# A change to a kernel

A Trainium2 kernel in raw Bass. Each change is traced through the code before it is run; then its result is given, and at the end why.

## The inputs

From the reference program:

~~~python
D_MODEL = 1024
BATCH = 1
SEQ = 2048
DEPTH = 1
CHUNK = 64
HEAD_DIM = 64
A_HEADS = 8
A_WIDTH = A_HEADS * HEAD_DIM
LEFT_CHUNKS = 8
BAND = (LEFT_CHUNKS + 1) * CHUNK
MAX_REL = 128
B_HEADS = 4
B_QK_DIM = HEAD_DIM
B_V_DIM = 2 * HEAD_DIM
B_WIDTH = B_HEADS * B_V_DIM
MIX_WIDTH = A_WIDTH + B_WIDTH
IN_WIDTH = 3 * A_WIDTH + 2 * (B_HEADS * 2 * B_QK_DIM) + B_WIDTH
ROPE_THETA = 500000.0
ROPE_DIM = B_QK_DIM // 4
Q_BLOCK = 128
N_EXPERTS = 32
TOP_K = 4
D_EXPERT = D_MODEL
SWIGLU_LIMIT = 7.0
SWIGLU_ALPHA = 1.702
EPS = 1e-6
NEG_INF = -1e30
N_MOD = 6
kernel_name = "hybrid_chunked_diffattn_moe_block"
_drawn_inputs = setup_inputs
def setup_inputs(seed: int = 0) -> dict:
    key = jax.random.key(seed)
    ks = jax.random.split(key, 24)
    f32 = jnp.float32
    nrm = lambda k, shp, sc: jax.random.normal(k, shp, f32) * sc
    x = nrm(ks[0], (BATCH, SEQ, D_MODEL), 1.0)
    c = nrm(ks[1], (BATCH, D_MODEL), 1.0)
    offset = jax.random.randint(ks[2], (BATCH, 1), 0, SEQ, dtype=jnp.int32)
    positions = (jnp.arange(SEQ, dtype=jnp.int32)[None, :] + offset).astype(jnp.int32)
    return {
        "x": x,
        "c": c,
        "positions": positions,
        "w_ada": nrm(ks[3], (DEPTH, D_MODEL, N_MOD * D_MODEL), 0.5 * D_MODEL ** -0.5),
        "b_ada": nrm(ks[4], (DEPTH, N_MOD * D_MODEL), 0.02),
        "g_mix_norm": 1.0 + nrm(ks[5], (DEPTH, D_MODEL), 0.02),
        "w_in": nrm(ks[6], (DEPTH, D_MODEL, IN_WIDTH), D_MODEL ** -0.5),
        "rel_bias": nrm(ks[7], (DEPTH, A_HEADS, 2 * MAX_REL + 1), 0.5),
        "lambda_q1": nrm(ks[8], (DEPTH, B_QK_DIM), 0.1),
        "lambda_k1": nrm(ks[9], (DEPTH, B_QK_DIM), 0.1),
        "lambda_q2": nrm(ks[10], (DEPTH, B_QK_DIM), 0.1),
        "lambda_k2": nrm(ks[11], (DEPTH, B_QK_DIM), 0.1),
        "g_subln": 1.0 + nrm(ks[12], (DEPTH, B_V_DIM), 0.02),
        "w_out": nrm(ks[13], (DEPTH, MIX_WIDTH, D_MODEL), MIX_WIDTH ** -0.5),
        "g_ffn_norm": 1.0 + nrm(ks[14], (DEPTH, D_MODEL), 0.02),
        "w_router": nrm(ks[15], (DEPTH, D_MODEL, N_EXPERTS), D_MODEL ** -0.5),
        "b_router": nrm(ks[16], (DEPTH, N_EXPERTS), 0.01),
        "w_gate_up": nrm(ks[17], (DEPTH, N_EXPERTS, D_MODEL, 2 * D_EXPERT), D_MODEL ** -0.5),
        "b_gate_up": nrm(ks[18], (DEPTH, N_EXPERTS, 2 * D_EXPERT), 0.02),
        "w_down": nrm(ks[19], (DEPTH, N_EXPERTS, D_EXPERT, D_MODEL), D_EXPERT ** -0.5),
        "b_down": nrm(ks[20], (DEPTH, N_EXPERTS, D_MODEL), 0.02),
        "g_final": 1.0 + nrm(ks[21], (D_MODEL,), 0.02),
    }
def setup_inputs(seed=0):
    import zlib
    import numpy as np
    out = dict(_drawn_inputs(seed))
    spreads = {}
    factors = {'g_mix_norm': 8.0,
     'rel_bias': 3.832,
     'lambda_q1': 4.527,
     'lambda_k1': 8.0,
     'lambda_q2': 200.0,
     'g_subln': 21.577,
     'g_ffn_norm': 3.436,
     'b_router': 4.693,
     'b_gate_up': 8.0,
     'b_down': 39.611,
     'g_final': 20.142,
     'lambda_k2': 3.482}
    for name, (base, spread) in spreads.items():
        noise = np.random.default_rng([zlib.crc32(name.encode()), seed]).standard_normal(out[name].shape)
        drawn = base * np.exp(spread * noise) if base else spread * noise
        out[name] = __import__('jax').numpy.asarray(drawn.astype(out[name].dtype))
    for name, factor in factors.items():
        out[name] = (out[name] * factor).astype(out[name].dtype)
    return out
~~~

## The kernel

This version passes the check below. Parts that the changes do not touch are left out, as marked.

~~~python
from contextlib import ExitStack
import numpy as np
import concourse.bass as bass
from concourse import mybir
P = 128
D = 1024
KT = D // P
SEQ = 2048
NT = SEQ // P
NG4 = SEQ // 512
NMOD = 6
HD = 64
# ... lines 13 to 18 left out
BAND_T = 5
BAND = BAND_T * P
MAX_REL = 128
RELW = 2 * MAX_REL + 1
# ... lines 23 to 30 stand in the diff
NEG = -1e30
LAM0 = 0.8 - 0.6
ROPE_HALF = 8
SCALE = HD ** -0.5
F32 = mybir.dt.float32
F32R = mybir.dt.float32r
I32 = mybir.dt.int32
# ... lines 38 to 41 left out
class Chain:
    def __init__(self, eng, sem, base=0):
        self.eng, self.sem, self.base, self.n = eng, sem, base, 0
# ... lines 45 to 48 left out
    def link(self, ins):
        self.add(ins)
        self.eng.wait_ge(self.sem, self.base + self.n)
def hold(eng, started, *waits):
    values = [(s, v if isinstance(v, int) else eng.to_reg(v)) for s, v in waits]
    eng.wait_ge(started, 1)
    for s, v in values:
        eng.wait_ge(s, v)
def build_program(nc, io):
    with ExitStack() as top:
        persistent = top
        def sb(ctx, name, shape, dt=F32):
            return ctx.enter_context(nc.sbuf_tensor(name, shape, dt))
        taken = []
        def sem(name):
            taken.append(nc.alloc_semaphore(name=name))
            return taken[-1]
        bank = [top.enter_context(nc.psum_tensor(f"bank{i}", [P, 512], F32)) for i in range(8)]
        ident = sb(persistent, "ident", [P, P])
        loaded = sem("constants_loaded")
        mod_d, o_d, acc_d, h2_d, list_d, toe_d = (
# ... lines 70 to 74 left out
        table = sb(persistent, "tile_table", [1, 128], I32)
# ... lines 76 to 86 left out
def stage1(nc, io, sb, sem, bank, ident, loaded, mod_d, toe_d, hT, cosT, sinT, rot):
    NCH = NMOD * D // 512
    with ExitStack() as ctx:
# ... lines 90 to 108 left out
        kh = sb(ctx, "kh", [P, SEQ])
# ... lines 110 to 126 left out
        xt_mm = sem("x_transposed")
# ... lines 128 to 133 left out
        pch = sem("stage1_pool_chain")
        toe_out = sem("toeplitz_stored")
        bias_out = sem("bias_tiles_stored")
        with nc.Block() as block:
            @block.sync
            def _(sp):
# ... lines 140 to 159 left out
            def _(pe):
                pe.wait_ge(c_rdy, 1)
                for n in range(NCH):
# ... lines 163 to 165 left out
                    for k in range(KT):
                        mm = pe.matmul(bank[n % 2][0:1, :], cact[:, k:k + 1], wada[:, n % 2, k, :],
                                       start=(k == 0), stop=(k == KT - 1))
                    mm.then_inc(m_mm, 1)
                    if n < 4:
                        pe.wait_ge(m_add, n + 1)
                        for j in range(4):
                            mm = pe.matmul(bank[2][:, 4 * n + j:4 * n + j + 1],
# ... lines 174 to 298 left out
def stage2(nc, io, sb, sem, bank, ident, o_d, toe_d, hT, cosT, sinT, rot):
    with ExitStack() as ctx:
# ... lines 301 to 308 left out
        PT = sb(ctx, "PT", [P, 4, 512])
# ... lines 310 to 321 left out
        go = sem("stage2_go")
        sconst = sem("stage2_constants")
        lamch, lam_dots, lam_exp = sem("lambda_chain"), sem("lambda_dots"), sem("lambda_exponentials")
        for group in ("A", "B"):
# ... lines 326 to 427 left out
            with nc.Block() as block:
# ... lines 429 to 548 left out
                def _(pool):
# ... lines 550 to 560 left out
                def _(dve):
# ... lines 562 to 574 left out
                    with dve.Fori(0, UNITS) as u:
                        ch = Chain(dve, s["dch"], u * PER)
                        for n in range(8):
                            cols = slice(n % 4 * 512, (n % 4 + 1) * 512)
                            raw, tmp = PT[:, n % 2, :], PT[:, 2 + n % 2, :]
# ... lines 580 to 591 left out
                        for step in range(NT + 1):
                            if step < NT:
# ... lines 594 to 598 left out
                                for c in range(2):
                                    for j, (kt, n) in enumerate(pieces):
# ... lines 601 to 608 left out
                                        cs = (kt - k0) * P
# ... lines 610 to 645 left out
def half(t):
# ... lines 647 to 650 left out
def stage3(nc, io, sb, sem, bank, ident, mod_d, o_d, acc_d, h2_d, list_d, table):
    with ExitStack() as ctx:
# ... lines 653 to 664 left out
        sq = sb(ctx, "sq3", [P, D])
# ... lines 666 to 672 left out
        iota = sb(ctx, "iota_e", [P, NE])
# ... lines 674 to 680 left out
        ex = sb(ctx, "ex", [P, 2, TOPK])
        es = sb(ctx, "es", [P, 2])
        oh = sb(ctx, "oh", [P, 2, TOPK, NE])
        M = sb(ctx, "M", [P, 2, NE])
        macc = sb(ctx, "macc", [P, NE])
        base = sb(ctx, "base", [P, 2, NE])
        ohs = sb(ctx, "ohs", [P, TOPK, NE])
# ... lines 688 to 696 stand in the diff
            "go", "constants_in", "weights_in", "oT_product", "oT_copied", "mix_product",
            "x1_ready", "squares_summed", "h2_ready", "h2T_product", "h2T_copied", "logits_product",
            "logits_copied", "exponentials", "max_negated", "onehots_ready", "ranks_product", "counts_added",
            "slots_ready", "pads_ready", "pool_chain", "prefilled",
# ... lines 701 to 703 left out
        o_in, x_in, acc_out, h2_out, scat = (
            [sem(f"s3_{n}{i}") for i in range(2)] for n in ("o_in", "x_in", "acc_stored", "h2_stored", "scattered"))
        NEARLY, NF, NM, NB = 7, 4, 5, 6
        with nc.Block() as block:
            @block.sync
            def _(sp):
                sp.dma_start(wout[:, :, :], io["w_out"].rearrange("(k p) n -> p k n", p=P)).then_inc(win, 16)
                for dst, src in ((gtm, mod_d[:, 2 * D:3 * D]), (sh2, mod_d[:, 3 * D:4 * D]),
                                 (g2s, mod_d[:, 4 * D:5 * D]), (g2, io["g_ffn_norm"])):
                    sp.dma_start(dst[:, :], src.broadcast_to([P, D])).then_inc(cin, 16)
                sp.dma_start(gsub[:, :], io["g_subln"].broadcast_to([P, P])).then_inc(cin, 16)
                sp.dma_start(br[:, :], io["b_router"].broadcast_to([P, NE])).then_inc(cin, 16)
                sp.dma_start(iota[:, :], io["iota_e"].broadcast_to([P, NE])).then_inc(cin, 16)
                sp.dma_start(eoff[:, :], io["expert_offset"].broadcast_to([P, NE])).then_inc(cin, 16)
                sp.dma_start(tri[:, :], io["tri"]).then_inc(cin, 16)
# ... lines 719 to 729 left out
            def _(pe):
                pe.wait_ge(cin, 176)
                pe.wait_ge(ini, 3)
                def step(t, b, early, front, middle, back):
                    if front:
                        pe.wait_ge(o_in[b], 16 * half(t - b) + 16)
                        pe.wait_ge(on_ok, B_HEADS * (t + 1))
                        for h in range(2):
                            wait(pe, oT_ev, 2 * t - 1 + h)
                            for j in range(4):
                                k = 4 * h + j
                                mm = pe.transpose(bank[h][:, j * P:(j + 1) * P], ot[:, b, k * P:(k + 1) * P],
# ... lines 742 to 745 left out
                        for h in range(2):
                            wait(pe, x1_ok, 2 * t - 1 + h)
                            for k in range(KT):
                                mm = pe.matmul(bank[2 + h][:, :], oT[:, b, k, :], wout[:, k, h * 512:(h + 1) * 512],
                                               start=(k == 0), stop=(k == KT - 1))
                            mm.then_inc(mix_mm, 1)
                    if middle:
                        c, tm = 1 - b, t - 1
                        pe.wait_ge(h2_ok, tm + 1)
                        for h in range(2):
                            wait(pe, hT_ev, 2 * tm - 1 + h)
                            for j in range(4):
                                k = 4 * h + j
                                mm = pe.transpose(bank[4 + h][:, j * P:(j + 1) * P], h2[:, c, k * P:(k + 1) * P],
# ... lines 760 to 763 left out
                        for k in range(KT):
                            mm = pe.matmul(bank[6][:, 0:NE], h2T[:, c, k, :], wr[:, k, :],
# ... lines 766 to 778 left out
            def _(act):
                def step(t, b, early, front, middle, back):
# ... lines 781 to 789 left out
                    if front:
                        act.wait_ge(x1_ok, 2 * t + 2)
                        wait(act, h2_ok, t)
                        act.activation(sq[:, :], xt[:, b, :], ACT.Square, accum_out=st[:, 0:1]).then_inc(sq_ok, 1)
                        act.wait_ge(ms_ok, t + 1)
                        act.activation(st[:, 2:3], st[:, 1:2], ACT.Sqrt).then_inc(rt_ok, 1)
                    if middle:
                        c, tm = 1 - b, t - 1
                        for h in range(2):
                            act.wait_ge(hT_mm, 2 * tm + 1 + h)
                            wait(act, lg_mm, tm - 1)
                            act.activation(h2T[:, c, 4 * h:4 * h + 4, :].rearrange("p a b -> p (a b)"),
                                           bank[4 + h][:, :], ACT.Copy).then_inc(hT_ev, 1)
                        act.wait_ge(nv_ok, tm + 1)
                        act.activation(ex[:, c, :], v8[:, c, 0:TOPK], ACT.Exp, bias=nv[:, c:c + 1],
                                       accum_out=es[:, c:c + 1]).then_inc(ex_ok, 1)
                pipelined(act, step)
            @block.gpsimd
            def _(pool):
# ... lines 809 to 822 stand in the diff
                        hold(pool, go, (x1_ok, 2 * t + 2))
                        pool.dma_start(acc_d[bass.ds(t * P, P), :], xt[:, b, :]).then_inc(acc_out[b], 16)
                        hold(pool, go, (h2_ok, t + 1))
                        pool.dma_start(h2_d[bass.ds(t * P, P), :], h2[:, b, :]).then_inc(h2_out[b], 16)
                    if back:
                        tb = t - 2
                        hold(pool, go, (slot_ok, tb + 1))
                        for k in range(TOPK):
# ... lines 831 to 834 left out
                for b in range(2):
                    pool.wait_ge(acc_out[b], 8 * NT)
                    pool.wait_ge(h2_out[b], 8 * NT)
                    pool.wait_ge(scat[b], 8 * NT * TOPK)
            @block.vector
            def _(dve):
                dve.wait_ge(cin, 176)
                dve.memset(ones[:, :], 1.0).then_inc(ini, 1)
                dve.memset(macc[:, :], 0.0).then_inc(ini, 1)
                dve.sem_inc(macc_ok, 1)
                dve.tensor_scalar(g2s[:, :], g2s[:, :], 1.0, None, ALU.add).then_inc(ini, 1)
                dve.wait_ge(ini, 3)
                dve.tensor_tensor(g2[:, :], g2[:, :], g2s[:, :], ALU.mult).then_inc(ini, 1)
                dve.tensor_scalar(gsub[:, :], gsub[:, :], 1.0 - LAM0, None, ALU.mult).then_inc(ini, 1)
                dve.wait_ge(ini, 5)
                dve.wait_ge(pref, 48)
                def step(t, b, early, front, middle, back):
                    if early:
                        ch = Chain(dve, che1, (t + 1) * NEARLY)
                        c = 1 - b
                        dve.wait_ge(o_in[c], 16 * half(t + 1 - c) + 16)
                        heads = ot[:, c, AW:D].rearrange("p (h d) -> p h d", h=B_HEADS)
                        ch.link(dve.tensor_scalar(osq[:, 0, :, :], heads, -2.0 ** 100, 2.0 ** 100, ALU.max, ALU.min))
                        ch.link(dve.scalar_tensor_tensor(osq[:, 1, :, :], osq[:, 0, :, :], 2.0 ** -80,
                                                         osq[:, 0, :, :], ALU.mult, ALU.mult))
                        ch.link(dve.tensor_reduce(hs[:, 0, :], osq[:, 1, :, :], AX, ALU.add))
                        ch.link(dve.tensor_scalar(hs[:, 3, :], hs[:, 0, :], 2.0 ** 48, 2.0 ** -40, ALU.is_le, ALU.mult))
# ... lines 862 to 866 left out
                        for h in range(B_HEADS):
                            dve.scalar_tensor_tensor(heads[:, h, :], heads[:, h, :], hs[:, 4, h:h + 1], gsub[:, :],
                                                     ALU.mult, ALU.mult).then_inc(on_ok, 1)
                        assert ch.n == NEARLY
                    if front:
                        ch = Chain(dve, chf, t * NF)
                        dve.wait_ge(x_in[b], 16 * half(t - b) + 16)
                        for h in range(2):
                            cs = slice(h * 512, (h + 1) * 512)
# ... lines 876 to 908 left out
                    if back:
                        tb = t - 2
                        ch = Chain(dve, chb, tb * NB)
                        wait(dve, scat[b], 16 * TOPK * half(tb - b))
# ... lines 913 to 915 left out
                        ch.link(dve.tensor_tensor(base[:, b, :], bank[7][:, 0:NE], eoff[:, :], ALU.add))
                        ch.link(dve.tensor_scalar(tokc[:, :], tokc[:, :], float(P), None, ALU.add))
                        dve.tensor_tensor(macc[:, :], macc[:, :], M[:, b, :], ALU.add).then_inc(macc_ok, 1)
                        for k in range(TOPK):
                            ch.link(dve.tensor_tensor_reduce(ohs[:, k, :], oh[:, b, k, :], base[:, b, :], 1.0, 0.0,
                                                             ALU.mult, ALU.add, slotf[:, b, k:k + 1]))
                        dve.tensor_copy(slot[:, b, :], slotf[:, b, :]).then_inc(slot_ok, 1)
                        assert ch.n == NB
# ... lines 924 to 1142 stand in the diff
    with ExitStack() as ctx:
        xf = sb(ctx, "xf", [P, R, D])
        yf = sb(ctx, "yf", [P, R, D])
        sq = sb(ctx, "sq5", [P, D])
# ... lines 1147 to 1151 left out
        cin, ss_ok, f_ok, vch, ms_ok, rt_ok = (sem(f"s5_{n}") for n in (
            "gain_in", "squares_summed", "result_ready", "vector_chain", "mean_square", "root"))
        x_in, f_out = ([sem(f"s5_{n}{i}") for i in range(R)] for n in ("rows_in", "result_stored"))
        with nc.Block() as block:
            @block.sync
            def _(sp):
                sp.dma_start(gf[:, :], io["g_final"].broadcast_to([P, D])).then_inc(cin, 16)
                with sp.Fori(0, NT // R) as i:
                    for j in range(R):
                        sp.wait_ge(f_ok, R * i)
                        sp.dma_start(xf[:, j, :], acc_d[bass.ds((i * R + j) * P, P), :]).then_inc(x_in[j], 16)
            @block.scalar
            def _(act):
# ... lines 1165 to 1172 left out
            def _(dve):
# ... lines 1174 to 1186 left out
            def _(pool):
# ... lines 1188 to 1194 left out
def shape_constants():
# ... lines 1196 to 1198 left out
    for base in (0, HD):
        for f in range(ROPE_HALF):
            lo, hi = base + f, base + ROPE_HALF + f
# ... lines 1202 to 1211 left out
def kernel(**inputs):
# ... lines 1213 to 1215 left out
    arrays = {
        "x": g["x"][0],
        "c_col": np.ascontiguousarray(g["c"].reshape(KT, P).T),
        "g_mix_col": np.ascontiguousarray(g["g_mix_norm"].reshape(KT, P).T),
        "positions": g["positions"],
        "w_ada": g["w_ada"][0], "b_ada": g["b_ada"],
        "w_in": g["w_in"][0],
        "rel_rev": np.ascontiguousarray(g["rel_bias"][0, :, ::-1]),
        "lambdas": np.concatenate([g["lambda_q1"], g["lambda_k1"], g["lambda_q2"], g["lambda_k2"]]),
        "g_subln": g["g_subln"],
# ... lines 1226 to 1232 stand in the diff
    }
    nc = _bacc.Bacc("TRN2", target_bir_lowering=False, num_devices=1)
    io = {n: nc.dram_tensor(f"in_{n}", a.shape, mybir.dt.from_np(a.dtype), kind="ExternalInput").ap()
          for n, a in arrays.items()}
    for n, shape in (("mod_scratch", (1, NMOD * D)), ("o_scratch", (SEQ, D)), ("acc_scratch", (ROWS, D)),
                     ("h2_scratch", (ROWS, D)), ("list_scratch", (NE * CAP, 2)), ("toe_scratch", (A_HEADS, TOE)),
                     ("bias_scratch", (A_HEADS, P, TOE))):
        io[n] = nc.dram_tensor(n, shape, F32, kind="Internal").ap()
    io["out"] = nc.dram_tensor("out_0", (SEQ, D), F32, kind="ExternalOutput").ap()
# ... lines 1242 to 1244 left out
~~~

## The check

Each version is built for the chip and then run in the instruction-level simulator with its race detector on. The run must end, and the outputs must be finite and agree with the reference within bounds. A version can fail by a data race, a semaphore race, a deadlock, NaN or inf, wrong values, a read of memory that it has not written, or a refusal by the build. The simulator fills memory that was never written with NaN and refuses most reads of bytes that still belong to an earlier tile.

## Change 1, to the kernel above

~~~diff
--- before.py
+++ after.py
@@ -23,8 +23,10 @@
 TOE = BAND + P - 1
 NE = 32
 TOPK = 4
-CAP = SEQ
-ROWS = SEQ + P
+TOK = 320
+CAP = -(-SEQ // TOK) * TOK + TOK
+PADS = CAP * NE // P
+ROWS = SEQ + PADS
 ALPHA = 1.702
 LIMIT = 7.0
 EPS = 1e-6
@@ -688,9 +690,8 @@
         slotf = sb(ctx, "slotf", [P, 2, TOPK])
         slot = sb(ctx, "slot", [P, 2, TOPK], I32)
         pay = sb(ctx, "pay", [P, 2, TOPK, 2])
-        padl = sb(ctx, "padl", [P, CAP * NE // P, 2])
+        padl = sb(ctx, "padl", [P, PADS, 2])
         cnt = sb(ctx, "cnt", [P, 4, NE])
-        cnti = sb(ctx, "cnti", [P, NE], I32)
         (go, cin, win, oT_mm, oT_ev, mix_mm, x1_ok, sq_ok, h2_ok, hT_mm, hT_ev, lg_mm, lg_ok,
          ex_ok, nv_ok, oh_ok, rk_mm, macc_ok, slot_ok, pads, pch, pref, ini, chf, chm,
          chb, che, cmm, tab_ok, on_ok, ms_ok, rt_ok, oms_ok, ort_ok, che1) = (sem(f"s3_{n}") for n in (
@@ -809,14 +810,14 @@
                 ch = Chain(pool, pch)
                 padi = padl[:, :, :].bitcast(I32)
                 ch.link(pool.memset(padl[:, :, :], 0.0))
-                pool.iota(padi[:, :, 0].rearrange("p (a b) -> p a b", b=P), [[0, CAP * NE // P // P], [1, P]],
-                          base=SEQ, channel_multiplier=0).then_inc(pads, 1)
+                pool.iota(padi[:, :, 0], [[1, PADS]], base=SEQ, channel_multiplier=0).then_inc(pads, 1)
                 ch.link(pool.memset(sq[:, :], 0.0))
-                pool.dma_start(acc_d[SEQ:ROWS, :], sq[:, :]).then_inc(pref, 16)
-                pool.dma_start(h2_d[SEQ:ROWS, :], sq[:, :]).then_inc(pref, 16)
+                for dst in (acc_d, h2_d):
+                    for i in range(PADS // P):
+                        pool.dma_start(dst[SEQ + i * P:SEQ + (i + 1) * P, :], sq[:, :]).then_inc(pref, 16)
                 pool.wait_ge(pads, 1)
                 pool.dma_start(list_d.rearrange("(p a) b -> p a b", p=P), padl[:, :, :]).then_inc(pref, 16)
-                pool.wait_ge(pref, 48)
+                pool.wait_ge(pref, 16 * (1 + 2 * PADS // P))
                 pool.sem_inc(go, 1)
                 def step(t, b, early, front, middle, back):
                     if front:
@@ -924,219 +925,296 @@
                 pipelined(dve, step)
                 ch = Chain(dve, che)
                 dve.wait_ge(cmm, 1)
-                ch.link(dve.tensor_scalar(cnt[:, 0, :], bank[7][:, 0:NE], float(P - 1), None, ALU.add))
-                ch.link(dve.tensor_copy(cnti[:, :], cnt[:, 0, :]))
-                ch.link(dve.tensor_scalar(cnti[:, :], cnti[:, :], 7, None, ALU.arith_shift_right))
-                ch.link(dve.tensor_copy(cnt[:, 1, :], cnti[:, :]))
-                ch.link(dve.tensor_scalar(cnt[:, 1, :], cnt[:, 1, :], 1.0, None, ALU.max))
+                ch.link(dve.tensor_copy(cnt[:, 0, :], bank[7][:, 0:NE]))
+                ch.link(dve.memset(cnt[:, 1, :], 1.0))
+                for j in range(1, CAP // TOK):
+                    ch.link(dve.scalar_tensor_tensor(cnt[:, 1, :], cnt[:, 0, :], float(j * TOK), cnt[:, 1, :],
+                                                     ALU.is_gt, ALU.add))
                 ch.link(dve.tensor_tensor_scan(cnt[:, 2, :], ones[:, 0:NE], cnt[:, 1, :], 0.0, ALU.mult, ALU.add))
                 ch.link(dve.tensor_tensor(cnt[:, 3, :], cnt[:, 2, :], cnt[:, 1, :], ALU.subtract))
                 ch.link(dve.tensor_copy(table[0:1, 0:NE], cnt[0:1, 1, :]))
                 ch.link(dve.tensor_copy(table[0:1, NE:2 * NE], cnt[0:1, 3, :]))
                 ch.link(dve.tensor_copy(table[0:1, 2 * NE:2 * NE + 1], cnt[0:1, 2, NE - 1:NE]))
 def stage4(nc, io, sb, sem, bank, ident, mod_d, acc_d, h2_d, list_d, table):
+    RAW, SPL = 3, 3
+    UPT, PPT = 12, 6
+    MT = D // P
+    subs = [(s, min(P, TOK - s * P)) for s in range(-(-TOK // P))]
+    NS = len(subs)
+    NX = 2 * NS
     with ExitStack() as ctx:
-        wgu = sb(ctx, "wgu", [P, 2, KT, 2 * D])
-        wd = sb(ctx, "wd", [P, KT, D])
-        bgu = sb(ctx, "bgu", [P, 2 * D])
+        raw = sb(ctx, "raw", [P, RAW, 2, KT, 256])
+        hi = [sb(ctx, f"w_hi{i}", [P, 2048], F32R) for i in range(SPL)]
+        lo = [sb(ctx, f"w_lo{i}", [P, 2048], F32R) for i in range(SPL)]
+        xg = sb(ctx, "xg", [P, NS, D])
+        x_hi = sb(ctx, "x_hi", [P, KT, TOK], F32R)
+        x_lo = sb(ctx, "x_lo", [P, KT, TOK], F32R)
+        a_hi = sb(ctx, "a_hi", [P, MT, TOK], F32R)
+        a_lo = sb(ctx, "a_lo", [P, MT, TOK], F32R)
+        a = sb(ctx, "a", [P, 2, TOK])
+        gate = sb(ctx, "gate", [P, TOK])
+        sig = sb(ctx, "sig", [P, TOK])
+        up = sb(ctx, "up", [P, TOK])
+        bgu = sb(ctx, "bgu", [P, NE * 2 * MT])
+        bcur = sb(ctx, "bcur", [P, 2 * MT])
         bd = sb(ctx, "bd", [P, D])
         gtf = sb(ctx, "gtf", [P, D])
-        xg = sb(ctx, "xg", [P, D])
-        xT = sb(ctx, "xT", [P, KT, P])
-        gate = sb(ctx, "gate", [P, 512])
-        sig = sb(ctx, "sig", [P, 512])
-        up = sb(ctx, "up", [P, 512])
-        a = sb(ctx, "a", [P, D])
-        aT = sb(ctx, "aT", [P, KT, P])
-        y = sb(ctx, "y", [P, D])
-        idn = sb(ctx, "idn", [P, 2])
-        idc = sb(ctx, "idc", [P, 2])
+        y = sb(ctx, "y", [P, NS, D])
+        idn = sb(ctx, "idn", [P, NS, 2])
+        idc = sb(ctx, "idc", [P, NS, 2])
         pidx = sb(ctx, "pidx", [P, 1])
-        (go, cin, wd_in, bg_in, bd_in, gu_mm, g_ev, tx_mm, tx_ev, a_ok, ta_mm, ta_ev, y_mm, y_ok,
-         li, xg_in, sc, idc_ok, sig_ok, gate_ok, gch, pch, tab) = (sem(f"s4_{n}") for n in (
-            "go", "constants_in", "down_in", "bias_gu_in", "bias_d_in", "gate_up_product",
-            "gate_up_read", "x_transposed", "xT_copied", "act_ready", "act_transposed", "aT_copied",
-            "down_product", "y_ready", "list_in", "rows_gathered", "scattered", "ids_current",
-            "sigmoid_ready", "gate_ready", "vector_chain", "pool_chain", "tab"))
-        gu_in = [sem(f"s4_gate_up_in{i}") for i in range(2)]
-        NG = 6
+        (go, cin, bd_in, gu_mm, g_ev, tx_mm, xhi_ok, xlo_ok, a_ok, ahi_ok, alo_ok, dn_mm, yb_ok, y_ok,
+         hi_ok, lo_ok, li, xg_in, sc, idc_ok, sig_ok, gch, bc_ok, pch) = (sem(f"s4_{n}") for n in (
+            "go", "constants_in", "bias_down_in", "gate_up_product", "gate_up_read", "x_transposed",
+            "x_high", "x_low", "act_ready", "act_high", "act_low", "down_product", "down_read", "y_ready",
+            "weights_high", "weights_low", "list_in", "rows_gathered", "scattered", "ids_current",
+            "sigmoid_ready", "vector_chain", "bias_current", "pool_chain"))
+        raw_in = [sem(f"s4_raw_in{i}") for i in range(RAW)]
+        NG = 2 * MT
+        LO0 = 2 * RAW
         def expert_tiles(eng, e):
-            n = eng.value_load(table[0:1, bass.ds(e, 1)], min_val=1, max_val=CAP // P)
-            b = eng.value_load(table[0:1, bass.ds(e + NE, 1)], min_val=0, max_val=TOPK * NT + NE)
+            n = eng.value_load(table[0:1, bass.ds(e, 1)], min_val=1, max_val=CAP // TOK)
+            b = eng.value_load(table[0:1, bass.ds(e + NE, 1)], min_val=0, max_val=TOPK * SEQ // TOK + NE)
             return n, b
+        def over_tiles(eng, tile):
+            with eng.Fori(0, NE) as e:
+                n, before = expert_tiles(eng, e)
+                with eng.Fori(0, n) as r:
+                    tile(e, r, before + r)
+        def total_tiles(eng):
+            return eng.value_load(table[0:1, 2 * NE:2 * NE + 1], min_val=NE, max_val=TOPK * SEQ // TOK + NE)
+        def split_views(u):
+            slot, half_ = (u // 2) % RAW, u % 2
+            h, l = hi[u % SPL], lo[u % SPL]
+            if u < MT:
+                src = raw[:, slot, :, :, half_ * P:(half_ + 1) * P].rearrange("p o k n -> p (o k) n")
+                return src, h[:, :].rearrange("p (a n) -> p a n", n=P), l[:, :].rearrange("p (a n) -> p a n", n=P)
+            src = raw[:, slot, half_, :, :].rearrange("p k n -> p (k n)")
+            return src, h[:, :], l[:, :]
+        def raw_arrived(eng, u, g):
+            p = u // 2
+            eng.wait_ge(raw_in[p % RAW], 32 * (2 * g + p // RAW) + 32)
         with nc.Block() as block:
             @block.sync
             def _(sp):
+                def load_pair(e, p, g):
+                    sp.wait_ge(lo_ok, UPT * g + 2 * p + 2)
+                    slot = p % RAW
+                    if p < 4:
+                        for o in range(2):
+                            c0 = o * D + p * 256
+                            sp.dma_start(raw[:, slot, o, :, :], io["w_gate_up"][bass.ds(e, 1), :, c0:c0 + 256]
+                                         .rearrange("o (k p) n -> p (o k) n", p=P)).then_inc(raw_in[slot], 16)
+                    else:
+                        for kh in range(2):
+                            sp.dma_start(raw[:, slot, kh, :, :].rearrange("p k n -> p (k n)")
+                                         .rearrange("p (k n) -> p k n", n=512),
+                                         io["w_down"][bass.ds(e, 1), kh * 512:(kh + 1) * 512,
+                                                      (p - 4) * 512:(p - 3) * 512]
+                                         .rearrange("o (k p) n -> p (o k) n", p=P)).then_inc(raw_in[slot], 16)
+                def tile(e, r, g):
+                    for p in range(PPT):
+                        load_pair(e, p, g)
+                        if p == 0:
+                            sp.wait_ge(y_ok, NX * g)
+                            sp.dma_start(bd[:, :], io["b_down"][bass.ds(e, 1), :].broadcast_to([P, D])).then_inc(bd_in, 16)
+                sp.dma_start(bgu[:, :], io["b_gate_up_col"]).then_inc(cin, 16)
                 sp.dma_start(gtf[:, :], mod_d[:, 5 * D:6 * D].broadcast_to([P, D])).then_inc(cin, 16)
                 sp.dma_start(pidx[:, :], io["partition_index"]).then_inc(cin, 16)
-                def load_gu(e, b):
-                    sp.dma_start(wgu[:, b, :, :], io["w_gate_up"][bass.ds(e, 1), :, :]
-                                 .rearrange("o (k p) n -> p (o k) n", p=P)).then_inc(gu_in[b], 16)
-                def load_down(e):
-                    before = sp.value_load(table[0:1, bass.ds(e + NE, 1)], min_val=0, max_val=TOPK * NT + NE)
-                    sp.wait_ge(g_ev, 4 * before)
-                    sp.dma_start(bgu[:, :], io["b_gate_up"][bass.ds(e, 1), :].broadcast_to([P, 2 * D])).then_inc(bg_in, 16)
-                    sp.wait_ge(y_mm, 2 * before)
-                    sp.dma_start(wd[:, :, :], io["w_down"][bass.ds(e, 1), :, :]
-                                 .rearrange("o (k p) n -> p (o k) n", p=P)).then_inc(wd_in, 16)
-                    sp.wait_ge(y_ok, 2 * before)
-                    sp.dma_start(bd[:, :], io["b_down"][bass.ds(e, 1), :].broadcast_to([P, D])).then_inc(bd_in, 16)
-                load_gu(0, 0)
-                with sp.Fori(0, NE // 2 - 1) as i:
-                    for b in range(2):
-                        load_down(2 * i + b)
-                        load_gu(2 * i + b + 1, 1 - b)
-                load_down(NE - 2)
-                load_gu(NE - 1, 1)
-                load_down(NE - 1)
+                over_tiles(sp, tile)
+                total = total_tiles(sp)
+                for p in range(2):
+                    load_pair(NE - 1, p, total)
             @block.tensor
             def _(pe):
-                def transpose_x(g, h, slot):
-                    pe.wait_ge(xg_in, 16 * g + 16)
-                    for j in range(4):
-                        k = 4 * h + j
-                        mm = pe.transpose(bank[slot][:, j * P:(j + 1) * P], xg[:, k * P:(k + 1) * P], ident[:, :])
+                def transpose_x(g, j):
+                    (s, rows), h = subs[j // 2], j % 2
+                    if not (isinstance(g, int) and j == 0):
+                        pe.wait_ge(xlo_ok, NX * g + j)
+                    for i in range(4):
+                        k = 4 * h + i
+                        mm = pe.transpose(bank[7][:, i * P:i * P + rows], xg[0:rows, s, k * P:(k + 1) * P],
+                                          ident[0:rows, 0:rows])
                     mm.then_inc(tx_mm, 1)
-                def transpose_a(g, h, slot):
-                    pe.wait_ge(a_ok, 2 * g + h + 1)
-                    for j in range(4):
-                        k = 4 * h + j
-                        mm = pe.transpose(bank[slot][:, j * P:(j + 1) * P], a[:, k * P:(k + 1) * P], ident[:, :])
-                    mm.then_inc(ta_mm, 1)
-                def down(g, half, c, first, last):
-                    for j in range(4):
-                        k = 4 * half + j
-                        mm = pe.matmul(bank[4 + c][:, :], aT[:, k, :], wd[:, k, c * 512:(c + 1) * 512],
-                                       start=first and j == 0, stop=last and j == 3)
-                    if last:
-                        mm.then_inc(y_mm, 1)
-                def tile(i, b, g):
-                    e = 2 * i + b
-                    pe.wait_ge(gu_in[b], 16 * i + 16)
-                    pe.wait_ge(tx_ev, 2 * g + 2)
-                    for q in range(4):
-                        h, u = q // 2, q % 2
-                        if q == 0:
-                            pe.wait_ge(g_ev, 4 * g)
-                        c0 = u * D + h * 512
-                        for k in range(KT):
-                            mm = pe.matmul(bank[q][:, :], xT[:, k, :], wgu[:, b, k, c0:c0 + 512],
-                                           start=(k == 0), stop=(k == KT - 1))
-                        mm.then_inc(gu_mm, 1)
-                    transpose_a(g, 0, 6)
-                    transpose_x(g + 1, 0, 7)
-                    pe.wait_ge(wd_in, 16 * e + 16)
-                    pe.wait_ge(ta_ev, 2 * g + 1)
-                    pe.wait_ge(y_ok, 2 * g)
-                    down(g, 0, 0, True, False)
-                    transpose_x(g + 1, 1, 6)
-                    pe.wait_ge(tx_ev, 2 * g + 3)
-                    transpose_a(g, 1, 7)
-                    down(g, 0, 1, True, False)
-                    pe.wait_ge(ta_ev, 2 * g + 2)
-                    down(g, 1, 0, False, True)
-                    down(g, 1, 1, False, True)
-                transpose_x(0, 0, 7)
-                transpose_x(0, 1, 6)
-                with pe.Fori(0, NE // 2) as i:
-                    for b in range(2):
-                        n, before = expert_tiles(pe, 2 * i + b)
-                        with pe.Fori(0, n) as r:
-                            tile(i, b, before + r)
+                def tile(e, r, g):
+                    pe.wait_ge(xlo_ok, NX * g + NX)
+                    for m in range(MT):
+                        pe.wait_ge(lo_ok, UPT * g + m + 1 + LO0)
+                        if m >= 2:
+                            pe.wait_ge(g_ev, 2 * MT * g + 2 * (m - 2) + 2)
+                        for o in range(2):
+                            out = bank[2 * (m % 2) + o][:, 0:TOK]
+                            for k in range(KT):
+                                at = slice((o * KT + k) * P, (o * KT + k + 1) * P)
+                                pe.matmul(out, hi[m % SPL][:, at], x_hi[:, k, :], start=(k == 0), stop=False)
+                                pe.matmul(out, hi[m % SPL][:, at], x_lo[:, k, :], start=False, stop=False)
+                                mm = pe.matmul(out, lo[m % SPL][:, at], x_hi[:, k, :], start=False,
+                                               stop=(k == KT - 1))
+                            mm.then_inc(gu_mm, 1)
+                    pe.wait_ge(xg_in, 16 * NS * g + 32 * NS)
+                    for c in range(2):
+                        for kh in range(2):
+                            d = 2 * c + kh
+                            u = MT + d
+                            pe.wait_ge(lo_ok, UPT * g + u + 1 + LO0)
+                            if c == 0:
+                                pe.wait_ge(alo_ok, MT * g + 4 * kh + 4)
+                            for s, rows in subs:
+                                if d == 2:
+                                    pe.wait_ge(yb_ok, NX * g + s + 1)
+                                tk = slice(s * P, s * P + rows)
+                                out = bank[4 + s][0:rows, :]
+                                for i in range(4):
+                                    k, at = 4 * kh + i, slice(i * 512, (i + 1) * 512)
+                                    pe.matmul(out, a_hi[:, k, tk], hi[u % SPL][:, at], start=(kh == 0 and i == 0),
+                                              stop=False)
+                                    pe.matmul(out, a_hi[:, k, tk], lo[u % SPL][:, at], start=False, stop=False)
+                                    mm = pe.matmul(out, a_lo[:, k, tk], hi[u % SPL][:, at], start=False,
+                                                   stop=(kh == 1 and i == 3))
+                                mm.then_inc(dn_mm, 1)
+                                if c == 0:
+                                    transpose_x(g + 1, NS * kh + s)
+                pe.wait_ge(xg_in, 16 * NS)
+                for j in range(NX):
+                    transpose_x(0, j)
+                over_tiles(pe, tile)
             @block.scalar
             def _(act):
-                def copy_x(g, h, slot):
-                    act.wait_ge(tx_mm, 2 * g + 1 + h)
-                    act.activation(xT[:, 4 * h:4 * h + 4, :].rearrange("p a b -> p (a b)"), bank[slot][:, :],
-                                   ACT.Copy).then_inc(tx_ev, 1)
-                def copy_a(g, h, slot):
-                    act.wait_ge(ta_mm, 2 * g + 1 + h)
-                    act.activation(aT[:, 4 * h:4 * h + 4, :].rearrange("p a b -> p (a b)"), bank[slot][:, :],
-                                   ACT.Copy).then_inc(ta_ev, 1)
-                def tile(g):
-                    for h in range(2):
-                        act.wait_ge(gate_ok, 2 * g + h + 1)
+                def split_hi(u, g):
+                    raw_arrived(act, u, g)
+                    src, h, _ = split_views(u)
+                    act.activation(h, src, ACT.Copy).then_inc(hi_ok, 1)
+                def split_next(u, g):
+                    if u < MT:
+                        act.wait_ge(gu_mm, 2 * MT * g + 2 * u + 2)
+                    else:
+                        act.wait_ge(dn_mm, 4 * NS * g + NS * (u - MT + 1))
+                    split_hi((u + SPL) % UPT, g + (u + SPL) // UPT)
+                def x_high(g, j):
+                    (s, rows), h = subs[j // 2], j % 2
+                    act.wait_ge(tx_mm, NX * g + j + 1)
+                    act.activation(x_hi[:, 4 * h:4 * h + 4, s * P:s * P + rows],
+                                   bank[7][:, :].rearrange("p (k n) -> p k n", n=P)[:, :, 0:rows],
+                                   ACT.Copy).then_inc(xhi_ok, 1)
+                def tile(e, r, g):
+                    for m in range(MT):
+                        act.wait_ge(g_ev, 2 * MT * g + 2 * m + 1)
                         act.activation(sig[:, :], gate[:, :], ACT.Sigmoid, scale=ALPHA).then_inc(sig_ok, 1)
-                    copy_a(g, 0, 6)
-                    copy_x(g + 1, 0, 7)
-                    copy_x(g + 1, 1, 6)
-                    copy_a(g, 1, 7)
-                copy_x(0, 0, 7)
-                copy_x(0, 1, 6)
-                with act.Fori(0, NE) as e:
-                    n, before = expert_tiles(act, e)
-                    with act.Fori(0, n) as r:
-                        tile(before + r)
+                        split_next(m, g)
+                        act.wait_ge(a_ok, MT * g + m + 1)
+                        act.activation(a_hi[:, m, :], a[:, m % 2, :], ACT.Copy).then_inc(ahi_ok, 1)
+                    for d in range(4):
+                        if d < 2:
+                            for s in range(NS):
+                                x_high(g + 1, NS * d + s)
+                        split_next(MT + d, g)
+                for u in range(SPL):
+                    split_hi(u, 0)
+                for j in range(NX):
+                    x_high(0, j)
+                over_tiles(act, tile)
             @block.vector
             def _(dve):
-                def tile(e, g):
+                def split_lo(u, g):
+                    dve.wait_ge(hi_ok, UPT * g + u + 1)
+                    src, h, l = split_views(u)
+                    dve.tensor_tensor(l, src, h, ALU.subtract).then_inc(lo_ok, 1)
+                def split_next(u, g):
+                    split_lo((u + SPL) % UPT, g + (u + SPL) // UPT)
+                def x_low(g, j):
+                    (s, rows), h = subs[j // 2], j % 2
+                    dve.wait_ge(xhi_ok, NX * g + j + 1)
+                    dst = (slice(None), slice(4 * h, 4 * h + 4), slice(s * P, s * P + rows))
+                    dve.tensor_tensor(x_lo[dst], bank[7][:, :].rearrange("p (k n) -> p k n", n=P)[:, :, 0:rows],
+                                      x_hi[dst], ALU.subtract).then_inc(xlo_ok, 1)
+                def act_low(g, m):
+                    dve.wait_ge(ahi_ok, MT * g + m + 1)
+                    dve.tensor_tensor(a_lo[:, m, :], a[:, m % 2, :], a_hi[:, m, :],
+                                      ALU.subtract).then_inc(alo_ok, 1)
+                def result(g, c, s, rows):
+                    cs = slice(c * 512, (c + 1) * 512)
+                    dve.wait_ge(dn_mm, 4 * NS * g + 2 * NS * c + NS + s + 1)
+                    dve.tensor_tensor(y[0:rows, s, cs], bank[4 + s][0:rows, :], bd[0:rows, cs],
+                                      ALU.add).then_inc(yb_ok, 1)
+                    dve.wait_ge(yb_ok, NX * g + NS * c + s + 1)
+                    dve.scalar_tensor_tensor(y[0:rows, s, cs], y[0:rows, s, cs], idc[0:rows, s, 1:2],
+                                             gtf[0:rows, cs], ALU.mult, ALU.mult).then_inc(y_ok, 1)
+                def tile(e, r, g):
                     ch = Chain(dve, gch, g * NG)
-                    dve.wait_ge(bg_in, 16 * e + 16)
-                    for h in range(2):
-                        cs = slice(h * 512, (h + 1) * 512)
-                        dve.wait_ge(gu_mm, 4 * g + 2 * h + 1)
-                        dve.tensor_tensor(gate[:, :], bank[2 * h][:, :], bgu[:, cs], ALU.add).then_inc(g_ev, 1)
-                        dve.wait_ge(g_ev, 4 * g + 2 * h + 1)
-                        dve.tensor_scalar(gate[:, :], gate[:, :], LIMIT, None, ALU.min).then_inc(gate_ok, 1)
-                        dve.wait_ge(gu_mm, 4 * g + 2 * h + 2)
-                        dve.tensor_tensor(up[:, :], bank[2 * h + 1][:, :], bgu[:, D + h * 512:D + (h + 1) * 512],
-                                          ALU.add).then_inc(g_ev, 1)
-                        dve.wait_ge(g_ev, 4 * g + 2 * h + 2)
-                        ch.link(dve.tensor_scalar(up[:, :], up[:, :], -LIMIT, LIMIT, ALU.max, ALU.min))
-                        dve.wait_ge(sig_ok, 2 * g + h + 1)
+                    dve.tensor_copy(bcur[:, :], bgu[:, bass.ds(e * 2 * MT, 2 * MT)]).then_inc(bc_ok, 1)
+                    dve.wait_ge(bc_ok, g + 1)
+                    for m in range(MT):
+                        dve.wait_ge(gu_mm, 2 * MT * g + 2 * m + 1)
+                        dve.tensor_scalar(gate[:, :], bank[2 * (m % 2)][:, 0:TOK], bcur[:, m:m + 1], LIMIT, ALU.add,
+                                          ALU.min).then_inc(g_ev, 1)
+                        dve.wait_ge(gu_mm, 2 * MT * g + 2 * m + 2)
+                        dve.tensor_scalar(up[:, :], bank[2 * (m % 2) + 1][:, 0:TOK], bcur[:, MT + m:MT + m + 1], -LIMIT,
+                                          ALU.add, ALU.max).then_inc(g_ev, 1)
+                        dve.wait_ge(g_ev, 2 * MT * g + 2 * m + 2)
+                        ch.link(dve.tensor_scalar(up[:, :], up[:, :], LIMIT, 1.0, ALU.min, ALU.add))
+                        if m:
+                            act_low(g, m - 1)
+                        split_next(m, g)
+                        dve.wait_ge(sig_ok, MT * g + m + 1)
                         ch.link(dve.tensor_tensor(gate[:, :], gate[:, :], sig[:, :], ALU.mult))
-                        dve.wait_ge(ta_mm, 2 * g + h)
-                        dve.scalar_tensor_tensor(a[:, cs], up[:, :], 1.0, gate[:, :], ALU.add,
-                                                 ALU.mult).then_inc(a_ok, 1)
-                        dve.wait_ge(a_ok, 2 * g + h + 1)
-                    dve.wait_ge(bd_in, 16 * e + 16)
+                        dve.tensor_tensor(a[:, m % 2, :], up[:, :], gate[:, :], ALU.mult).then_inc(a_ok, 1)
+                        dve.wait_ge(a_ok, MT * g + m + 1)
+                    act_low(g, MT - 1)
+                    dve.wait_ge(bd_in, 16 * g + 16)
                     dve.wait_ge(idc_ok, g + 1)
-                    dve.wait_ge(sc, 16 * g + 16)
-                    for c in range(2):
-                        cs = slice(c * 512, (c + 1) * 512)
-                        dve.wait_ge(y_mm, 2 * g + c + 1)
-                        ch.link(dve.tensor_tensor(y[:, cs], bank[4 + c][:, :], bd[:, cs], ALU.add))
-                        dve.scalar_tensor_tensor(y[:, cs], y[:, cs], idc[:, 1:2], gtf[:, cs], ALU.mult,
-                                                 ALU.mult).then_inc(y_ok, 1)
+                    dve.wait_ge(sc, 16 * NS * g + 16 * NS)
+                    for d in range(4):
+                        for s, rows in subs:
+                            if d % 2 == 1:
+                                result(g, d // 2, s, rows)
+                            if d < 2:
+                                x_low(g + 1, NS * d + s)
+                        split_next(MT + d, g)
                     assert ch.n == NG
-                dve.wait_ge(cin, 32)
-                dve.memset(y[:, :], 0.0).then_inc(go, 1)
-                with dve.Fori(0, NE) as e:
-                    n, before = expert_tiles(dve, e)
-                    with dve.Fori(0, n) as r:
-                        tile(e, before + r)
+                dve.sem_inc(lo_ok, LO0)
+                dve.wait_ge(cin, 48)
+                dve.memset(y[:, :, :], 0.0).then_inc(go, 1)
+                for u in range(SPL):
+                    split_lo(u, 0)
+                for j in range(NX):
+                    x_low(0, j)
+                over_tiles(dve, tile)
             @block.gpsimd
             def _(pool):
-                pool.wait_ge(cin, 32)
-                pool.memset(idc[:, :], 0.0).then_inc(pch, 1)
+                pool.wait_ge(cin, 48)
+                pool.memset(idc[:, :, :], 0.0).then_inc(pch, 1)
                 pool.wait_ge(pch, 1)
-                pool.tensor_scalar(idc[:, 0:1].bitcast(I32), pidx[:, 0:1], float(SEQ), None, ALU.add).then_inc(pch, 1)
-                hold(pool, go, (pch, 2))
+                for s in range(NS):
+                    pool.tensor_scalar(idc[:, s, 0:1].bitcast(I32), pidx[:, 0:1], float(SEQ + s * P), None,
+                                       ALU.add).then_inc(pch, 1)
+                hold(pool, go, (pch, 1 + NS))
                 def scatter():
-                    pool.indirect_dma_start(acc_d, bass.IndirectOffsetOnAxis(ap=idc[:, 0:1].bitcast(I32), axis=0),
-                                            y[:, :], None, compute_op=ALU.add).then_inc(sc, 16)
+                    for s, rows in subs:
+                        pool.indirect_dma_start(
+                            acc_d, bass.IndirectOffsetOnAxis(ap=idc[0:rows, s, 0:1].bitcast(I32), axis=0),
+                            y[0:rows, s, :], None, compute_op=ALU.add).then_inc(sc, 16)
                 def gather():
-                    pool.indirect_dma_start(xg[:, :], None, h2_d, bass.IndirectOffsetOnAxis(
-                        ap=idn[:, 0:1].bitcast(I32), axis=0)).then_inc(xg_in, 16)
+                    for s, rows in subs:
+                        pool.indirect_dma_start(xg[0:rows, s, :], None, h2_d, bass.IndirectOffsetOnAxis(
+                            ap=idn[0:rows, s, 0:1].bitcast(I32), axis=0)).then_inc(xg_in, 16)
                 def tile(e, r, g):
-                    pool.dma_start(idn[:, :], list_d[bass.ds(e * CAP + r * P, P), :]).then_inc(li, 16)
-                    hold(pool, go, (li, 16 * g + 16), (tx_mm, 2 * g))
+                    for s, rows in subs:
+                        pool.dma_start(idn[0:rows, s, :],
+                                       list_d[bass.ds(e * CAP + r * TOK + s * P, rows), :]).then_inc(li, 16)
+                    hold(pool, go, (li, 16 * NS * g + 16 * NS), (tx_mm, NX * g))
                     gather()
-                    hold(pool, go, (y_ok, 2 * g))
+                    hold(pool, go, (y_ok, NX * g))
                     scatter()
-                    hold(pool, go, (sc, 16 * g + 16), (xg_in, 16 * g + 16))
-                    pool.tensor_copy(idc[:, :], idn[:, :]).then_inc(idc_ok, 1)
+                    hold(pool, go, (sc, 16 * NS * g + 16 * NS), (xg_in, 16 * NS * g + 16 * NS))
+                    pool.tensor_copy(idc[:, :, :], idn[:, :, :]).then_inc(idc_ok, 1)
                     hold(pool, go, (idc_ok, g + 1))
-                with pool.Fori(0, NE) as e:
-                    n, before = expert_tiles(pool, e)
-                    with pool.Fori(0, n) as r:
-                        tile(e, r, before + r)
-                total = pool.value_load(table[0:1, 2 * NE:2 * NE + 1], min_val=NE, max_val=TOPK * NT + NE)
-                hold(pool, go, (tx_mm, 2 * total))
+                over_tiles(pool, tile)
+                total = total_tiles(pool)
+                hold(pool, go, (tx_mm, NX * total))
                 gather()
-                hold(pool, go, (y_ok, 2 * total))
+                hold(pool, go, (y_ok, NX * total))
                 scatter()
-                hold(pool, go, (sc, 16 * total + 16), (xg_in, 16 * total + 16))
+                hold(pool, go, (sc, 16 * NS * total + 16 * NS), (xg_in, 16 * NS * total + 16 * NS))
                 pool.sem_inc(go, 1)
 def stage5(nc, io, sb, sem, acc_d):
     R = 4
@@ -1226,7 +1304,8 @@
         "w_out": g["w_out"][0],
         "g_ffn_norm": g["g_ffn_norm"],
         "w_router": g["w_router"][0], "b_router": g["b_router"],
-        "w_gate_up": g["w_gate_up"][0], "b_gate_up": g["b_gate_up"][0],
+        "w_gate_up": g["w_gate_up"][0],
+        "b_gate_up_col": np.ascontiguousarray(g["b_gate_up"][0].reshape(NE * 2 * D // P, P).T),
         "w_down": g["w_down"][0], "b_down": g["b_down"][0],
         "g_final": g["g_final"][None, :],
         **shape_constants(),
~~~

### Trace

1. Diff inventory, in order.
- Constants: TOK = 320, CAP = 7·320 + 320 = 2560, PADS = 2560·32/128 = 640, ROWS = 2688.
- Stage 3 buffers: `padl` is [P, 640, 2]; `cnti` goes.
- Stage 3 pool prologue: the iota pattern changes, pad fills become 5 per tensor, and the pool waits for `pref` at 16·(1 + 10) = 176.
- Stage 3 tail: tile counts come from `is_gt` sums in `cnt`, then `table`.
- Stage 4 buffers: `raw`, `hi`, `lo`, `xg`, `x_hi`, `x_lo`, `a_hi`, `a_lo`, `y`, `idn`, `idc` and others. Banks 0-3 take gate/up, 4-6 take down, 7 takes transposes. Semaphores are partly new.
- Stage 4 queues: sp, pe, act, dve and pool bodies are all rewritten for 320-token tiles (`subs` of 128, 128, 64; NS = 3, NX = 6).
- Host: `b_gate_up_col` is [P, 512].

2. Space in stage 4, bytes per partition: raw 49152, hi and lo 49152, xg 12288, x pair 20480, a pair 20480, a 2560, gate/sig/up 3840, bgu and bcur 2112, bd and gtf 8192, y 12288, indices about 52. The sum is about 180600, plus small persistent buffers. That is far under 208 KiB. Stage 3 grows by 1024 and loses 128; its total is not printed.

3. Pad indices. `padi[p, a]` = 2048 + a, and the list position is p·640 + a. A tile starts at e·2560 + r·320, so its 320 entries stay distinct modulo 640, and the largest is 2687 < ROWS. An expert holds at most 2048 tokens, so n ≤ 7. The last tile ends at 2240 ≤ 2560. This closes, given an `expert_offset` that follows CAP (its line is left out).

4. Stage 3 prefill: who reads `sq`, and until when? The pool zeroes `sq` and issues ten DMAs with source `sq[:, :]`, five for `acc_d` and five for `h2_d`, each `.then_inc(pref, 16)`. An eleventh DMA stores `padl`. The pool's own wait became 176. The vector queue, in lines the diff does not touch, still has `dve.wait_ge(pref, 48)`. Before the change three DMAs gave exactly 48, so this wait meant that all had landed. Now the total is 176.

5. Which increments can meet 48? All eleven DMAs can be in flight together: between the first ten nothing waits on `pref`, and `pads` concerns only the iota. The Trainium skill's page on DMA says that DMAs in one queue are not ordered in completion, that each DMA's 16 increments come from engines finishing independently, and that DMAs in flight on one semaphore can fill each other's count. So 48 may come from the first three, or from parts of four or more. This wait can be met by different increments, and the remaining 128 are not ordered with it.

6. Does another line order the fills before `sq` is reused? The scalar queue at t = 0 waits `x1_ok` ≥ 2, then runs `act.activation(sq[:, :], xt[:, b, :], ACT.Square, ...)`. `x1_ok` comes from the vector front step, behind `x_in` and the mix product. The printed PE front waits are `o_in`, `on_ok` and its own evacuations, none behind the pool's `pref` 176 or `go`. `go` is tested by the pool's holds only, in printed lines. So the write to `sq` is unordered with up to eight DMA reads of it. A late fill could put squares into pad rows. This is a data race behind the same stale wait, but it comes later in the run, after loads, transposes and matmuls.

7. Stage 3 tail. `cnt[:, 1]` starts at 1 and gains one for each j·320 exceeded, j = 1..7. For 320 tokens n = 1, for 321 n = 2. The base links wait after each instruction, and bank 7 is read as one PSUM input. Closed.

8. Weight ring. `sem_inc(lo_ok, 6)` lets pairs 0, 1, 2 load at once. Pair 3 at g = 0 needs 8, that is u = 0 and 1 split, which frees slot 0. `raw_in` for p = 3 waits 32 + 32 = 64, with slot 0 reissued only after its first use. For g = 1, p = 0 it waits 96. PE at m = 0 waits 1 + 6. At the end sp loads two pairs at `total`, and the last `split_next` calls use u = 0, 1, 2, which is pairs 0 and 1. No missing load.

9. Activation path. `gate` is overwritten at m + 1 only after `sig_ok` for m. `a[:, m % 2]` is rewritten at m + 2 after `act_low` consumed m. Banks 0-3 are reused at m after `g_ev` ≥ 16g + 2(m−2) + 2, so both reads of m − 2 are done.

10. Down path. Banks 4-6 for c = 1 wait `yb_ok` ≥ 6g + s + 1. For c = 0 of tile g + 1, the required `lo_ok` for u = 8 is incremented by the vector queue after all of tile g's results. Bank 7: transpose j waits `xlo_ok` ≥ 6g + j, the last reader of the previous content. `x_hi` for g + 1 is written after `tx_mm`, which PE raises after tile g's gate products, and matmuls complete in order.

11. Gather and scatter. The gather of g waits `tx_mm` ≥ 6g and the scatter `y_ok` ≥ 6g. PE's mid-tile wait is 48g + 96, met by the pool's gather at g + 1, whose needs PE already satisfied. No cycle shows.

12. One more read: `pool.tensor_copy(idc[:, :, :], idn[:, :, :])` covers partitions 64-127 of s = 2, while the list DMA writes only `idn[0:64, 2, :]`. Those bytes are never written under that name. Later uses take `idc[0:rows, ...]`, so no value would spread, but the read itself is suspect. It lies in stage 4, well after stage 3's prologue.

13. Ranking. The stale `dve.wait_ge(pref, 48)` is met first, at the start of stage 3, on every schedule. It is a partial wait on a semaphore that eleven unordered DMAs raise. The `sq` data race follows from it, then the `idn` read. The forecast is a semaphore race at that wait, with the data race on `sq` as the nearest alternative label.

Verdict before the run: it fails with a semaphore race (chance of passing: 4 in 100).

### Result

The version failed with a semaphore race.

~~~text
SemaphoreRace: DVE (I-7513) waits for semaphore $121 s3_prefilled >= 48, which can be met by Pool (I-7326) (incremented it to 16), Pool (I-7327) (incremented it to 32), Pool (I-7328) (incremented it to 48) and also by Pool (I-7334) (incremented it to 144), Pool (I-7335) (incremented it to 160), Pool (I-7337) (incremented it to 176): on hardware the wait may pass after either.
~~~

## Trying a fix

Steps 4 and 5 found this fault. `s3_prefilled` is `pref`: eleven Pool DMAs raise it to 176, while DVE's stale `dve.wait_ge(pref, 48)` can be met by several of them. The repair must count all eleven. The patch also initialises the `idn` bytes that step 12 suspects.

~~~diff
--- before.py
+++ after.py
@@ -849,5 +849,5 @@
                 dve.tensor_scalar(gsub[:, :], gsub[:, :], 1.0 - LAM0, None, ALU.mult).then_inc(ini, 1)
                 dve.wait_ge(ini, 5)
-                dve.wait_ge(pref, 48)
+                dve.wait_ge(pref, 16 * (1 + 2 * PADS // P))
                 def step(t, b, early, front, middle, back):
                     if early:
@@ -1184,9 +1184,10 @@
                 pool.wait_ge(cin, 48)
                 pool.memset(idc[:, :, :], 0.0).then_inc(pch, 1)
-                pool.wait_ge(pch, 1)
+                pool.memset(idn[:, :, :], 0.0).then_inc(pch, 1)
+                pool.wait_ge(pch, 2)
                 for s in range(NS):
                     pool.tensor_scalar(idc[:, s, 0:1].bitcast(I32), pidx[:, 0:1], float(SEQ + s * P), None,
                                        ALU.add).then_inc(pch, 1)
-                hold(pool, go, (pch, 1 + NS))
+                hold(pool, go, (pch, 2 + NS))
                 def scatter():
                     for s, rows in subs:
~~~

At 176 every prefill DMA has landed, so no subset can meet the wait, and the scalar queue's later write to `sq` is ordered behind it through `x1_ok`. In stage 4 two memsets and three index writes make `pch` 5, which matches `2 + NS`, and the list DMAs come after that hold. No space is added. The remaining risk is a fault in the rewritten stage 4 or a left-out line that still assumes the old pads. Chance of passing: 80 in 100.

The patched version passed the check.

The run confirms that the patched version passes; it was not run on a chip. Waiting for 176 cures the fault and gives up only the early start of the vector steps, before the other fills land. The `idn` memset came in the same run, so neither the need for it nor the doubt of step 12 is proven. The tile size and the larger pads of the change are kept.

## Why change 1 failed

DMAs in flight on one semaphore fill each other's count, and only the full total of those in flight proves that all have landed. The message applies that rule, and the Trainium skill's DMA page supports it. In the kernel before the change three DMAs gave exactly 48, so the same line waited for everything.

The early pass is real on a chip. Before `act.activation(sq[:, :], ...)` the printed waits are `x1_ok` and `wait(act, h2_ok, t)`, neither of them on `pref`, and the printed lines put nothing but this vector wait between it and the fills that read `sq`. Late fills could then write squares into pad rows. Whether an output would change is not run. Pad entries carry weight 0 from `padl`, so it is likely not visible.

The trace in hindsight. The forecast was right. Steps 4 and 5 decided it. Step 6 is false where it says "up to eight DMA reads of it": by the trace's own partial-count argument, 48 increments can be spread over all eleven DMAs with none complete, so up to ten reads of `sq` can be open. The first result settles the stale wait only. The `sq` race of step 6 is closed in the patched version by the same wait. The `idn` read of step 12 was not reached in the failing run, and the patched version initialises those bytes first, so no run shows whether the read alone would fail. Step 3 rested on an unprinted `expert_offset` line, and step 6 reached only printed PE waits.

To carry over. When a change alters how many instructions raise a semaphore, find every wait on that semaphore on every queue, unchanged lines included, and compare each with the new total. A wait for less than the total is sound where each increment that it leaves out is ordered after the wait, or after the increments that it counts.
